# A change to a kernel

A Trainium2 kernel in raw Bass. Each change is traced through the code before it is run; then its result is given, and at the end why.

## The inputs

From the reference program:

~~~python
D_MODEL = 1024
BATCH = 1
SEQ = 256
DEPTH = 1
CHUNK = 64
N_MEM = 256
EPS = 1e-6
SB_HEADS = 8
SB_HEAD_DIM = 64
SB_WIDTH = SB_HEADS * SB_HEAD_DIM
SB_Q_BLOCK = 128
GDN_HEADS = 4
GDN_HEAD_DIM = 128
GDN_WIDTH = GDN_HEADS * GDN_HEAD_DIM
CONV_WIDTH = 4
X_HEADS = 4
X_HEAD_DIM = D_MODEL // X_HEADS
PEER_HEADS = 8
PEER_KEYS = 128
PEER_EXPERTS = PEER_KEYS * PEER_KEYS
PEER_TOPK = 16
PEER_QDIM = 256
PEER_TOKEN_BLOCK = 128
IN_SPLIT_SIZES = (SB_WIDTH, SB_WIDTH, SB_WIDTH, GDN_WIDTH, GDN_WIDTH, GDN_WIDTH, GDN_WIDTH,
                  GDN_HEADS, GDN_HEADS, D_MODEL, D_MODEL)
IN_COLS = 3 * SB_WIDTH + 4 * GDN_WIDTH + 2 * GDN_HEADS + 2 * D_MODEL
GLA_HEADS = 4
GLA_DK = 128
GLA_DV = 128
GLA_LOWRANK = 16
GLA_TAU = 16.0
GLA_QK = GLA_HEADS * GLA_DK
GLA_V = GLA_HEADS * GLA_DV
SGU_GROUPS = 4
SGU_GROUP_DIM = 128
SGU_BLOCK = 128
SGU_W = SGU_GROUPS * SGU_GROUP_DIM
PEER_DKEY = 256
PEER_NKEYS = 128
PEER_EXPERTS_2 = PEER_NKEYS * PEER_NKEYS
def setup_inputs(seed=0):
    out = dict(first_inputs(seed))
    for name, value in second_inputs(seed + 1).items():
        if name != "x":
            out[name + "_2"] = value
    return out
def setup_inputs(seed=0):
    import zlib
    import numpy as np
    out = dict(_drawn_inputs(seed))
    spreads = {}
    factors = {'g_cross': 3.327,
     'g_mem': 2.79,
     'gla_norm_g_2': 67.424,
     'sgu_ln_g_2': 154.462,
     'sgu_ln_b_2': 156.218,
     'sgu_b_2': 74.261,
     'g_peer': 3.065,
     'norm2_g_2': 21.175}
    for name, (base, spread) in spreads.items():
        noise = np.random.default_rng([zlib.crc32(name.encode()), seed]).standard_normal(out[name].shape)
        drawn = base * np.exp(spread * noise) if base else spread * noise
        out[name] = __import__('jax').numpy.asarray(drawn.astype(out[name].dtype))
    for name, factor in factors.items():
        out[name] = (out[name] * factor).astype(out[name].dtype)
    return out
~~~

## The kernel

This version passes the check below. Parts that the changes do not touch are left out, as marked.

~~~python
from contextlib import ExitStack
import concourse.bass as bass
from concourse import mybir
ALU = mybir.AluOpType
ACT = mybir.ActivationFunctionType
AX = mybir.AxisListType
F32 = mybir.dt.float32
F32R = mybir.dt.float32r
I32 = mybir.dt.int32
U32 = mybir.dt.uint32
P = 128
S = 256
NT = S // P
D = 1024
KD = D // P
BANK = 512
# ... lines 17 to 25 left out
TAPS = 4
XH, XD = 4, 256
NM = 256
PH, TOPK, NK = 8, 16, 128
LOWRANK = 16
GLA_TAU = 16.0
RAW, SPLIT, PARTS = 4, 2, 2
UNIT_COLS = 2 * P
UNIT = KD * UNIT_COLS
# ... lines 35 to 46 stand in the diff
        self.sem, self.base, self.n = sem, 0, 0
    def up(self, by=1):
        self.n += by
        return by
    def at(self, k):
        return self.base + k
# ... lines 53 to 60 stand in the diff
    def named(self, name):
# ... lines 62 to 71 stand in the diff
    def load_gains(self, sp):
        while self.gains_loaded < min(len(self.gains), self.gains_used + GAIN_SLOTS):
            k = self.gains_loaded
            sig = self.named(f"gain_in{k % GAIN_SLOTS}")
            sp.dma_start(self.gain[:, k % GAIN_SLOTS, :],
                         self.gains[k].partition_broadcast(P)).then_inc(sig.sem, sig.up(16))
            self.gains_loaded += 1
# ... lines 79 to 115 stand in the diff
        return t[:, m % SPLIT, b * n:(b + 1) * n]
    def raw_part(self, m, b):
        n = self.units[m][1] * self.units[m][2] // PARTS
        return self.raw(m)[:, b * n:(b + 1) * n]
    def high(self, act, upto):
# ... lines 121 to 130 stand in the diff
                                      ACT.Copy).then_inc(self.named("weights_high").sem, 1)
            self.high_parts += 1
    def low(self, v, upto):
        while self.low_parts < upto:
            m, b = divmod(self.low_parts, PARTS)
            v.wait_ge(self.named("weights_high").sem, self.low_parts + 1)
            self.nc.vector.tensor_tensor(self.part(self.w_lo, m, b), self.raw_part(m, b), self.part(self.w_hi, m, b).bitcast(F32),
                                         ALU.subtract).then_inc(self.named("weights_low").sem, 1)
            self.low_parts += 1
    def split_weights(self, m):
        kt, cols = self.units[m][1:]
        return tuple(t[:, m % SPLIT, 0:kt * cols].rearrange("p (k n) -> p k n", k=kt) for t in (self.w_hi, self.w_lo))
class Filler:
    def __init__(self, K, src, units, dsts):
        self.K, self.src, self.units, self.dsts = K, src, units, dsts
        self.out = K.named("filled")
        self.out_base, self.chunk, self.evacuations = self.out.n, 0, 0
        done = K.named("projected")
# ... lines 149 to 151 left out
        K = self.K
        ps, mm = K.ps, K.nc.tensor.matmul
        done = K.named("projected")
# ... lines 155 to 161 left out
                pe.wait_ge(K.named("weights_low").sem, PARTS * m + quarter // 2 + 1)
# ... lines 163 to 171 left out
        act.wait_ge(self.K.named("projected").sem, self.K.used_at[self.units[u]])
# ... lines 173 to 175 left out
def stage_setup(K, A):
    nc = K.nc
# ... lines 178 to 185 stand in the diff
            sp.dma_start(K.X[:, :, :], A["x"].rearrange("(t p) d -> p t d", p=P)).then_inc(x_in.sem, x_in.up(16))
# ... lines 187 to 251 left out
        def _(v):
# ... lines 253 to 256 left out
            for b in range(2):
                r = slice(b * CH, (b + 1) * CH)
                for dst, src in ((K.id64, K.ident), (K.up64, K.upper), (K.low64, K.lower)):
                    nc.vector.tensor_copy(dst[r, :], src[r, r]).then_inc(blocks.sem, blocks.up())
                nc.vector.tensor_copy(K.level64[r, :, :], K.level[r, :, r]).then_inc(blocks.sem, blocks.up())
            v.wait_ge(params_out.sem, params_out.at(2))
            nc.vector.memset(K.sgu_wT[CH:P, :, 0:CH], 0.0).then_inc(params_out.sem, params_out.up())
# ... lines 264 to 270 stand in the diff
def stage_norm(K, items, sp_extra=None):
    nc = K.nc
    ps = K.ps
    sq_act, sq_vec, std, inv = K.named("mean_square_act"), K.named("mean_square_vec"), K.named("std"), K.named("inv_std")
    normed, t_ps = K.named("normed"), K.named("transposed_psum")
    t_act, t_vec = K.named("transposed_act"), K.named("transposed_vec")
# ... lines 277 to 341 left out
def cols_jobs(K, units, src, dst, op, engine, arg=None, scale=1.0):
    out, c = [], 0
    for n in units:
        cols = K.units[n][2]
# ... lines 346 to 354 left out
def rows_jobs(K, units, src, dst, op, engine, scale=1.0):
    out, c = [], 0
    for n in units:
        cols = K.units[n][2]
# ... lines 359 to 361 left out
def stage_project(K, jobs, splits=(), split_waits={}, conv=None, norm_next=False, sigmoid=None):
    nc = K.nc
    ps = K.ps
    done, e_act, e_vec, step, wlo, s_hi, s_lo, padded, taps, silu, gate = (K.named(n) for n in (
        "projected", "evacuated_act", "evacuated_vec", "evacuation_step", "weights_low",
        "operand_high", "operand_low", "conv_padded", "conv_taps", "conv_silu", "gate_sigmoid"))
# ... lines 368 to 379 left out
    first = [j for j in range(len(jobs)) if j == 0 or jobs[j][1] != jobs[j - 1][1]]
# ... lines 381 to 387 stand in the diff
            K.load_gains(sp)
            K.reload(sp, prefetch)
# ... lines 390 to 491 left out
def stage_stick_breaking(K, qT, kT, v_rows, o_pair, fill):
    nc = K.nc
    ps = K.ps
    G = 4
    NG = SB_HEADS // G
# ... lines 497 to 503 stand in the diff
        aw = lg
# ... lines 505 to 625 left out
def stage_delta_rule(K, cv, gzT, ba, o_pair, fill, gate, x_rows):
    nc = K.nc
    ps = K.ps
    sg = K.named
    NB = NT * GH
    with ExitStack() as ctx, nc.Block() as block:
        def sb(name, shape, dt=F32):
            return K.sb("gd_" + name, shape, dt, ctx)
# ... lines 634 to 640 left out
        last = fill.units[-1]
# ... lines 642 to 646 left out
        X_, XT, ZT = (sb(n, [P, NT, GH, CH]) for n in ("X", "XT", "ZT"))
# ... lines 648 to 652 left out
        states, scaled = kr, vb[:, 0, :, :]
# ... lines 654 to 666 stand in the diff
            "gd_rhs", "gd_beta_decayed", "gd_solved_psum", "gd_w_psum", "gd_solved", "gd_w", "gd_q_decayed"))
# ... lines 668 to 674 stand in the diff
# ... lines 675 to 1057 left out
def stage_cross_attention(K, qT, kT, v_rows, o_pair):
    nc = K.nc
    ps = K.ps
    sg = K.named
# ... lines 1062 to 1068 stand in the diff
        m_ = K.sb("x_m", [P, NT, XH], ctx=ctx)
# ... lines 1070 to 1117 left out
        def _(act):
# ... lines 1119 to 1124 left out
            for c in range(KD // 2):
                act.wait_ge(o_ps.sem, o_ps.at(c + 1))
                nc.scalar.activation(o_pair[0][:, 2 * c:2 * c + 2, :], ps[:, c, :].rearrange("p (c s) -> p c s", s=S),
                                     ACT.Copy).then_inc(o_out.sem, o_out.up())
    K.end_stage()
def stage_gla_sgu(K, qT, kr, vr, rT, alT, suT, sv, ya_pair, yb_pair, fill):
    nc = K.nc
    ps = K.ps
# ... lines 1133 to 1141 stand in the diff
        zl, lg, ek = (sb(n, [P, NT, GW]) for n in ("z", "lg", "ek"))
        kd = lg
        dc = sb("dc", [P, NT, GH, 2])
        St = sb("S", [P, NCH, GH, P])
# ... lines 1146 to 1262 left out
        def _(act):
# ... lines 1264 to 1297 left out
            for n, (y, pair) in enumerate(((ybT, yb_pair), (yaT, ya_pair))):
                act.wait_ge(y_made.sem, y_made.at(1 + n))
                ac.activation(pair[0][:, :, :], y[:, :, :], ACT.Copy).then_inc(y_high.sem, y_high.up())
            fill.evacuate(act, ACT.Sigmoid)
# ... lines 1302 to 1308 stand in the diff
    HEADS = NT * PH
    ROWS = HEADS * TOPK
    PER_T = PH * TOPK
    FIRST_LAST = ROWS - TOPK
# ... lines 1313 to 1331 stand in the diff
        scores = sb("scores", [P, NT, 2 * PH * NK])
        idx = sb("idx", [P, NT, PH * TOPK], I32)
# ... lines 1334 to 1338 left out
        eq = sb("eq", [P, 2, TOPK, TOPK])
        sel = sb("sel", [P, 2, TOPK])
# ... lines 1341 to 1349 stand in the diff
        hidden, active, weight = (sb(n, [P, 2, TOPK]) for n in ("hidden", "active", "weight"))
        c1 = cand[:, :, :].rearrange("p a b -> p (a b)")
        c2 = cand2[:, :, :].rearrange("p a b -> p (a b)")
# ... lines 1353 to 1373 stand in the diff
        def _(v):
            ve = nc.vector
            def top_k(g, part):
                T, h = divmod(g, PH)
                hs = scores[:, T, h * 2 * NK:(h + 1) * 2 * NK].rearrange("p (a n) -> p a n", a=2)
                def after(n):
# ... lines 1380 to 1386 stand in the diff
                    ve.max(tv[:, 1, 0:8], hs[:, 1, :]).then_inc(tk.sem, 1)
                    after(1)
# ... lines 1389 to 1459 left out
            v.wait_ge(std.sem, std.at(1))
            ve.reciprocal(iv[:, :], sd[:, :]).then_inc(inv.sem, inv.up())
            v.wait_ge(sg(f"gain_in{gain_slot}").sem, 16 * gain_load)
            v.wait_ge(inv.sem, inv.at(1))
# ... lines 1464 to 1481 stand in the diff
                    v.wait_ge(u_in[i % RING].sem, u_in[i % RING].at(16 * (i // RING + 1)))
                    if i >= 2:
# ... lines 1484 to 1499 stand in the diff
                j = FIRST_LAST + s
# ... lines 1501 to 1523 stand in the diff
                nc.scalar.activation(gate[:, g % 2, :], shifted[:, g % SHIFTS, :], ACT.Exp,
                                     accum_out=gsum[:, g % 2:g % 2 + 1]).then_inc(g_exp.sem, 1)
                nc.scalar.activation(K.unread[:, :], K.ones[:, 0:1], gelu).then_inc(ready.sem, 1)
            def tokens_out(T):
                nc.scalar.activation(tokens(T), K.XN[:, T, :], ACT.Copy).then_inc(x_ps.sem, 1)
            nc.scalar.activation(K.XN[:, 0, :], K.X[:, 0, :], ACT.Square, scale=float(D) ** -0.5,
                                 accum_out=ss[:, 0:1]).then_inc(sq_act.sem, sq_act.up())
# ... lines 1531 to 1565 stand in the diff
                act.wait_ge(wts.sem, wts.at(g + 1))
                for s in range(TOPK):
# ... lines 1568 to 1571 left out
                    if n >= DIAGS:
                        act.wait_ge(pe_used.sem, pe_used.at(n - DIAGS + 1))
                    nc.scalar.activation(diag[:, n % DIAGS, :], K.ident[:, :], ACT.Copy,
# ... lines 1575 to 1588 stand in the diff
            def gather_u(i):
# ... lines 1590 to 1686 stand in the diff
    nc = K.nc
# ... lines 1688 to 1694 left out
def program(nc, A, out):
    with ExitStack() as root:
        K = Core(nc, root)
# ... lines 1698 to 1706 stand in the diff
        K.in_chunk = sb("in_chunk", [P, 2, P])
        K.id64, K.up64, K.low64 = (sb(name, [P, CH]) for name in ("id64", "up64", "low64"))
        K.level64 = sb("level64", [P, len(LEVELS), CH])
        K.eps, K.unread = sb("eps", [P, 1]), sb("unread", [P, 1])
        K.iota16i, K.iota16 = sb("iota16i", [P, TOPK], I32), sb("iota16", [P, TOPK])
        K.NPROW = TAPS * 3 * GH + 1 + GH
        K.prow, K.pcol = sb("prow", [64, P]), sb("pcol", [P, 64])
        K.gdn_gain = K.pcol[:, TAPS * 3 * GH:TAPS * 3 * GH + 1]
        K.gla_gain = K.pcol[:, TAPS * 3 * GH + 1:K.NPROW]
        K.wgu = sb("wgu", [LOWRANK, GW])
        K.a_log, K.a_exp, K.dt_bias = sb("a_log", [P, GH]), sb("a_exp", [P, GH]), sb("dt_bias", [P, GH])
        K.sgu_wT = sb("sgu_wT", [P, GH, P])
        K.gains = [A[n] for n in ("g_mix", "g_cross", "g_mem", "g_peer", "g_final", "norm1_g", "norm2_g", "final_g")]
# ... lines 1720 to 1722 left out
        add = K.add_units
        u_conv, u_sb, u_gz, u_ba = add(W1, 3 * SB_W, 3 * GW), add(W1, 0, 3 * SB_W), add(W1, 3 * SB_W + 3 * GW, GW), add(W1, 3 * SB_W + 4 * GW, 2 * GH)
        u_gate1 = add(W1, gates1, 2 * D)
# ... lines 1726 to 1740 stand in the diff
# ... lines 1741 to 1754 left out
        with ExitStack() as c:
# ... lines 1756 to 1767 left out
                        raw = sb("raw", [P, 3 * GH, S + TAPS - 1], ctx=c4)
# ... lines 1769 to 1779 left out
# ... lines 1780 to 1788 stand in the diff
                def loads(sp):
                    sp.dma_start(mem[:, :, :], A["mem"].rearrange("(t p) d -> p t d", p=P)).then_inc(mem_in.sem, mem_in.up(16))
                    sp.dma_start(sk1[:, :, :], A["peer_subkeys"].rearrange("c n d -> n c d")).then_inc(sk_dma.sem, sk_dma.up(16))
# ... lines 1792 to 1802 left out
# ... lines 1803 to 1812 stand in the diff
# ... lines 1813 to 1819 left out
                with ExitStack() as c3:
# ... lines 1821 to 1832 left out
# ... lines 1833 to 1839 stand in the diff
    "x": (S, D), "mem": (NM, D), "g_mix": (D,), "w_in": (D, 3 * SB_W + 4 * GW + 2 * GH + 2 * D),
# ... lines 1841 to 1856 left out
    arrays, A = {}, {}
    for name, shape in _SHAPES.items():
        arrays["in_" + name] = _np.ascontiguousarray(inputs[name]).reshape(shape)
        ap = nc.dram_tensor("in_" + name, shape, F32, kind="ExternalInput").ap()
        A[name if name in _KEEP or not name.endswith("_2") else name[:-2]] = ap
# ... lines 1862 to 1865 left out
~~~

## The check

Each version is built for the chip and then run in the instruction-level simulator with its race detector on. The run must end, and the outputs must be finite and agree with the reference within bounds. A version can fail by a data race, a semaphore race, a deadlock, NaN or inf, wrong values, a read of memory that it has not written, or a refusal by the build. The simulator fills memory that was never written with NaN and refuses most reads of bytes that still belong to an earlier tile.

## Change 1, to the kernel above

~~~diff
--- before.py
+++ after.py
@@ -35,12 +35,11 @@
 CHUNKS = 8
 GAIN_SLOTS = 2
 TK_STEPS, TK_PARTS, TK_SHIFTED = 27, 8, 18
-RING = 8
-LAG = 16
+RING, VRING = 8, 20
+QSTEPS = PH + 1
 DIAGS = 12
 LAST_VEC = [2, 5, 7, 10, 13, 15]
 SHIFTS = 3
-LOW_AT = [3, 8, 18, 34, 50]
 LEVELS = [1, 2, 4, 8, 16, 32]
 class Signal:
     def __init__(self, sem):
@@ -53,8 +52,7 @@
 class Core:
     def __init__(self, nc, ctx):
         self.nc, self.ctx, self.signals, self.names = nc, ctx, {}, {}
-        self.units, self.slot_of, self.loaded, self.load_limit = [], [], 0, 0
-        self.own_arrival, self.raw_query, self.query_ends = {}, None, []
+        self.units, self.loaded, self.load_limit = [], 0, 0
         self.used_at, self.high_parts, self.low_parts, self.reloads = {}, 0, 0, 0
         self.gains, self.gains_loaded, self.gains_used = [], 0, 0
         self.ps = ctx.enter_context(nc.psum_tensor("ps", [P, BANKS, BANK], F32))
@@ -62,10 +60,15 @@
         if name not in self.signals:
             self.signals[name] = Signal(self.ctx.enter_context(self.nc.semaphore(name)))
         return self.signals[name]
-    def sb(self, name, shape, dt=F32, ctx=None):
+    def sb(self, name, shape, dt=F32, ctx=None, side=None):
         n = self.names[name] = self.names.get(name, 0) + 1
         name = name if n == 1 else f"{name}_{n}"
-        return (ctx or self.ctx).enter_context(self.nc.sbuf_tensor(name, shape, dt))
+        return (ctx or self.ctx).enter_context(self.nc.sbuf_tensor(name, shape, dt, side=side))
+    def open_layer(self):
+        layer = ExitStack()
+        self.XNT = tuple(self.sb(n, [P, KD, S], F32R, layer) for n in ("XNT_high", "XNT_low"))
+        self.w_hi, self.w_lo = (self.sb(n, [P, SPLIT, UNIT], F32R, layer) for n in ("w_hi", "w_lo"))
+        return layer
     def end_stage(self):
         for s in self.signals.values():
             s.base = s.n
@@ -79,37 +82,28 @@
     def sqrt_table(self):
         sig = self.named("sqrt_table")
         self.nc.scalar.activation(self.unread[:, :], self.ones[:, 0:1], ACT.Sqrt).then_inc(sig.sem, sig.up())
-    def add_units(self, w, c0, cols, width=UNIT_COLS, ring=None):
+    def add_units(self, w, c0, cols, width=UNIT_COLS):
         kt = w.shape[0] // P
         first = len(self.units)
         for c in range(c0, c0 + cols, width):
             n = min(width, c0 + cols - c)
-            in_ring = ring is None or len(self.units) - first < ring
-            self.slot_of.append(sum(1 for r in self.slot_of if r is not None) if in_ring else None)
             self.units.append((w.rearrange("(k p) n -> p k n", p=P)[:, :, c:c + n], kt, n))
         return list(range(first, len(self.units)))
     def raw(self, m):
         kt, cols = self.units[m][1:]
-        if self.slot_of[m] is None:
-            return self.raw_query[:, 0:kt * cols]
-        return self.wring[:, self.slot_of[m] % RAW, 0:kt * cols]
+        return self.wring[:, m % RAW, 0:kt * cols]
     def load_unit(self, sp):
-        while self.loaded < len(self.units) and self.slot_of[self.loaded] is None:
-            self.loaded += 1
-        if self.loaded >= min(len(self.units), self.load_limit):
+        if self.loaded >= self.load_limit:
             return
         m = self.loaded
         view, kt, _cols = self.units[m]
-        sig = self.named(f"weights_in{self.slot_of[m] % RAW}")
+        sig = self.named(f"weights_in{m % RAW}")
         sp.dma_start(self.raw(m).rearrange("p (k n) -> p k n", k=kt), view).then_inc(sig.sem, 16)
         self.loaded += 1
-    def next_limit(self, after):
-        return min([len(self.units)] + [e for e in self.query_ends if e > after + 1])
     def reload(self, sp, upto):
         while self.reloads < upto:
-            if self.slot_of[self.reloads] is not None:
-                sp.wait_ge(self.named("weights_low").sem, PARTS * (self.reloads + 1))
-                self.load_unit(sp)
+            sp.wait_ge(self.named("weights_low").sem, PARTS * (self.reloads + 1))
+            self.load_unit(sp)
             self.reloads += 1
     def part(self, t, m, b):
         n = self.units[m][1] * self.units[m][2] // PARTS
@@ -121,10 +115,7 @@
         while self.high_parts < upto:
             m, b = divmod(self.high_parts, PARTS)
             if b == 0:
-                if self.slot_of[m] is None:
-                    act.wait_ge(self.named("query_weights_in").sem, self.own_arrival[m])
-                else:
-                    act.wait_ge(self.named(f"weights_in{self.slot_of[m] % RAW}").sem, 16 * (self.slot_of[m] // RAW + 1))
+                act.wait_ge(self.named(f"weights_in{m % RAW}").sem, 16 * (m // RAW + 1))
                 if m >= SPLIT:
                     act.wait_ge(self.named("projected").sem, self.used_at[m - SPLIT])
             self.nc.scalar.activation(self.part(self.w_hi, m, b), self.raw_part(m, b),
@@ -178,8 +169,8 @@
     ps = K.ps
     const = K.named("constants")
     x_in, params_in = K.named("x_in"), K.named("params_in")
-    params_ps, params_out = K.named("params_in_psum"), K.named("params_in_sbuf")
-    chk, blocks = K.named("pool_step"), K.named("diagonal_blocks")
+    params_ps, params_out = K.named("rows_psum"), K.named("rows_out")
+    chk, blocks = K.named("pool_step"), K.named("diagonals")
     with nc.Block() as block:
         @block.sync
         def _(sp):
@@ -264,7 +255,7 @@
         @block.scalar
         def _(act):
             act.wait_ge(params_in.sem, 16 * 7)
-            nc.scalar.activation(K.a_exp[:, :], K.a_log[:, :], ACT.Exp).then_inc(K.named("a_exp_out").sem, K.named("a_exp_out").up())
+            nc.scalar.activation(K.a_exp[:, :], K.a_log[:, :], ACT.Exp).then_inc(K.named("gate_exp").sem, K.named("gate_exp").up())
             act.wait_ge(chk.sem, chk.n)
             K.sqrt_table()
     K.end_stage()
@@ -381,7 +372,7 @@
     last_unit = jobs[-1][1]
     for j, job in enumerate(jobs):
         K.used_at[job[1]] = done.n + j + 1
-    prefetch = min(last_unit + 2, len(K.units))
+    prefetch = min(last_unit + 2, K.load_limit)
     with nc.Block() as block:
         @block.sync
         def _(sp):
@@ -497,7 +488,7 @@
     A, R = G * S, G * (S + P)
     z_ps, z_even, abs_out, sp_done, sp_masked, suffix, a_step, v_exp, masked, o_ps, o_out, o_low = (K.named(n) for n in (
         "att_scores", "sb_even_scores", "sb_abs", "softplus", "sb_softplus_masked", "suffix_psum", "log_step", "att_weights",
-        "sb_weights_masked", "heads_out_psum", "heads_out", "heads_out_low"))
+        "sb_weights_masked", "heads_out_psum", "heads_out", "operand_low"))
     with ExitStack() as ctx, nc.Block() as block:
         lg = K.sb("sb_log", [P, NG, R], ctx=ctx)
         sp_ = K.sb("sb_sp", [P, NG, R], ctx=ctx)
@@ -654,13 +645,13 @@
         q_, k_, v_ = (cv[:, GH * n:GH * (n + 1), :] for n in range(3))
         egq, oT = k_, v_
         rows_ps, rows_out, squares, norm_ps, norm_inv, k_n, q_n = (sg(n) for n in (
-            "gd_rows_psum", "gd_rows", "gd_squares", "gd_norm_psum", "gd_norm_inverse", "gd_k_normalised", "gd_q_normalised"))
+            "rows_psum", "rows_out", "gd_squares", "gd_norm_psum", "inv_std", "normed", "gd_q_normalised"))
         dt_added, gate_exp, softplus, g_step, g_ready, beta_step, beta_rdy, gb_ready = (sg(n) for n in (
-            "gd_dt_added", "gd_gate_exp", "softplus", "gd_g_step", "gd_g", "gd_beta_step", "gd_beta", "gd_g_spread"))
+            "decay_logits", "gate_exp", "softplus", "gd_g_step", "gd_g", "gd_beta_step", "gd_beta", "gd_g_spread"))
         cum_ps, gc_ps, gc_all, cum_out, col_exp, diff_rdy, expo, dec, gc_exp = (sg(n) for n in (
-            "gd_cum_psum", "gd_cum_chunk_psum", "gd_cum_all_psum", "gd_cum", "gd_cum_exp", "gd_difference", "gd_exponents", "decays", "gd_cum_all_exp"))
+            "gd_cum_psum", "gd_cum_chunk_psum", "gd_cum_all_psum", "gd_cum", "cum_exp", "gd_difference", "gd_exponents", "decays", "gd_cum_all_exp"))
         gram_k, gram_q, masks, low_beta, A_rdy, qk_rdy, kt_ps, kt_out = (sg(n) for n in (
-            "gd_gram_k", "gd_gram_q", "gd_masked_gram", "gd_low_beta", "gd_A", "gd_qk", "gd_k_rows_psum", "gd_k_rows"))
+            "gd_gram_k", "gd_gram_q", "gd_masked_gram", "gd_low_beta", "gd_A", "gd_qk", "keys_psum", "keys_out"))
         q_lev, x_first, z_ps, z_out, xT_ps, x_ps, xT_out, x_out = (sg(n) for n in (
             "gd_level_A", "gd_first_x_psum", "gd_z_psum", "gd_z", "gd_xT_psum", "gd_x_psum", "gd_xT", "gd_x"))
         rhs, be_rdy, sol_ps, w_ps, sol_out, w_out, qdec = (sg(n) for n in (
@@ -668,7 +659,7 @@
         ws_ps, v_new, kv_ps, scaled_rdy, state, o_ps, o_out = (sg(n) for n in (
             "gd_ws_psum", "gd_v_new", "kv_psum", "gd_state_scaled", "state", "heads_out_psum", "heads_out"))
         o_sq, on_ps, on_ln, on_inv, o_gain, o_gated, o_high, o_low = (sg(n) for n in (
-            "heads_squares", "heads_norm_psum", "gd_o_norm_ln", "heads_norm_inverse", "gd_o_gain", "gd_o_gated", "heads_out_high", "heads_out_low"))
+            "heads_squares", "heads_norm_psum", "gd_o_norm_ln", "heads_norm_inverse", "gd_o_gain", "gated_out", "operand_high", "operand_low"))
         gated, x_in = sg("gate_sigmoid"), sg("x_in")
         def bc(col, w):
             return col.unsqueeze(len(col.shape)).to_broadcast(list(col.shape) + [w])
@@ -1062,7 +1053,7 @@
     sc = float(XD) ** -0.5
     s_ps, mx, nmx, ex, den, w_rdy, wt_ps, wt_out, o_ps, o_out, o_low = (sg(n) for n in (
         "att_scores", "x_max", "x_neg_max", "softmax_exp", "softmax_inverse_sum", "att_weights", "transposed_psum", "transposed_vec",
-        "heads_out_psum", "heads_out", "heads_out_low"))
+        "heads_out_psum", "heads_out", "operand_low"))
     with ExitStack() as ctx, nc.Block() as block:
         pr = K.sb("x_p", [P, NT, XH, NM], ctx=ctx)
         pT = K.sb("x_pT", [P, NM // P, XH, S], ctx=ctx)
@@ -1133,9 +1124,9 @@
     sg = K.named
     (lo_ps, z_rdy, l_rdy, la_rdy, sfx, kdec, kdr, kv_ps, st, o_ps, o_out, osq, on_ps, on_sd, vs,
      mean, var, lsd, vn_r, mix, y_made, y_high) = (sg(n) for n in (
-         "gl_logits", "gl_z", "log_step", "gl_log_decay", "suffix_psum", "decays", "gl_k_decayed", "kv_psum", "state",
+         "decay_logits", "gl_z", "log_step", "gl_log_decay", "suffix_psum", "decays", "cum_exp", "kv_psum", "state",
          "heads_out_psum", "heads_out", "heads_squares", "heads_norm_psum", "heads_norm_inverse", "evacuation_step",
-         "gl_mean", "mean_square_act", "std", "normed", "gl_mixed", "gl_y", "heads_out_high"))
+         "gl_mean", "mean_square_act", "std", "normed", "gl_mixed", "gated_out", "operand_high"))
     with ExitStack() as ctx, nc.Block() as block:
         def sb(name, shape, dt=F32):
             return K.sb("gl_" + name, shape, dt, ctx)
@@ -1302,7 +1293,7 @@
             K.high(act, PARTS * (f[-1] + 2))
             fill.evacuate(act, ACT.Sigmoid)
     K.end_stage()
-def stage_peer(K, units, wq, sk, nkeys, sk_dma, table_u, table_v, gelu):
+def stage_peer(K, wq, sk, nkeys, sk_dma, table_u, table_v, gelu):
     nc = K.nc
     ps = K.ps
     sg = K.named
@@ -1313,19 +1304,15 @@
     nb = -(-nkeys // 4)
     sq_act, sq_vec, std, inv, normed, t_ps, t_act, t_vec = (sg(n) for n in (
         "mean_square_act", "mean_square_vec", "std", "inv_std", "normed", "transposed_psum", "transposed_act", "transposed_vec"))
-    sk_ps, sk_out, q_out, s_ps, s_out = (sg("key_" + n) for n in ("psum", "T", "query", "scores", "scores_out"))
-    p_in, p_hi, p_lo, done = sg("query_weights_in"), sg("weights_high"), sg("weights_low"), sg("projected")
-    n0 = units[0]
-    for p, m in enumerate(units):
-        K.used_at[m] = done.n + p + 1
-        if p >= 2:
-            K.own_arrival[m] = p_in.n + 16 * (p - 1)
+    sk_ps, sk_out = sg("keys_psum"), sg("keys_out")
+    q_out, s_ps, s_out = (sg("key_" + n) for n in ("query", "scores", "scores_out"))
+    q_in, done = [sg(n) for n in ("first_query_in", "second_query_in", "other_queries_in")], sg("projected")
     u_used, pe_used, vec_used = sg("u_used"), sg("v_used_pe"), sg("v_used_vec")
     u_in = [sg(f"u_in{g}") for g in range(RING)]
-    v_in = [sg(f"v_in{g}") for g in range(RING)]
+    v_in = [sg(f"v_in{g}") for g in range(VRING)]
     tk, picked = sg("topk_step"), sg("experts_picked")
     g_exp, g_inv, act_r, wts, dia, out_r, ready, x_ps = (sg(n) for n in (
-        "softmax_exp", "softmax_inverse_sum", "ex_activated", "ex_weights", "ex_diagonal", "ex_added", "ex_table_ready", "ex_tokens_in_psum"))
+        "softmax_exp", "softmax_inverse_sum", "ex_activated", "ex_weights", "diagonals", "ex_added", "ex_table_ready", "ex_tokens_in_psum"))
     with ExitStack() as ctx, nc.Block() as block:
         def sb(name, shape, dt=F32):
             return K.sb("ex_" + name, shape, dt, ctx)
@@ -1341,9 +1328,9 @@
         shifted = sb("shifted", [P, SHIFTS, TOPK])
         ss, sd, iv = sb("ss", [P, NT]), sb("sd", [P, NT]), sb("iv", [P, NT])
         qT = sb("query", [P, 2, 2, S])
-        K.raw_query = sb("raw_query", [P, UNIT])
+        xT = sb("xT", [P, KD, S])
         ub = K.wring.rearrange("p a b -> p (a b)").rearrange("p (r d) -> p r d", d=D)
-        vbuf = sb("v", [P, RING, D])
+        vbuf = sb("v", [P, VRING, D])
         uj = (sb("uj", [P, D])[:, :], K.XN[:, 0, :])
         diag = sb("diag", [P, DIAGS, P])
         gate, gsum, ginv = sb("gate", [P, 2, TOPK]), sb("gsum", [P, 2]), sb("ginv", [P, 2])
@@ -1353,21 +1340,29 @@
         gain_slot, gain_load = K.gains_used % GAIN_SLOTS, K.gains_used // GAIN_SLOTS + 1
         def tokens(T):
             return ps[:, 2 * NT + 2 * T:2 * NT + 2 * T + 2, :].rearrange("p b c -> p (b c)")
+        def query_weights(p):
+            if p < 2:
+                flat = K.wring[:, p, :]
+            else:
+                flat = vbuf[:, RING + 2 * (p - 2):RING + 2 * (p - 1), :].rearrange("p r d -> p (r d)")
+            return flat.rearrange("p (k n) -> p k n", k=KD)
+        def step(k):
+            return (0, k, k + 1) if k < NT else (k - 1, 0, NT)
+        def query_bank(k):
+            return k if k < NT else 6 + k % 2
         def on_vector(j):
             return j >= FIRST_LAST and j - FIRST_LAST in LAST_VEC
         def on_tensor(j):
             return j if j < FIRST_LAST else FIRST_LAST + sum(1 for i in range(FIRST_LAST, j) if not on_vector(i))
         def v_arrived(eng, j):
-            eng.wait_ge(v_in[j % RING].sem, v_in[j % RING].at(16 * (j // RING + 1)))
+            eng.wait_ge(v_in[j % VRING].sem, v_in[j % VRING].at(16 * (j // VRING + 1)))
         @block.sync
         def _(sp):
             K.load_gains(sp)
-            for p in range(2, PH):
-                if p > 2:
-                    sp.wait_ge(p_lo.sem, PARTS * (n0 + p))
-                sp.dma_start(K.raw(n0 + p).rearrange("p (k n) -> p k n", k=KD), K.units[n0 + p][0]).then_inc(p_in.sem, 16)
+            for p in range(PH):
+                sp.dma_start(query_weights(p), wq.rearrange("(k p) n -> p k n", p=P)[:, :, p * UNIT_COLS:(p + 1) * UNIT_COLS]
+                             ).then_inc(q_in[min(p, 2)].sem, 16)
             sp.wait_ge(u_used.sem, u_used.at(ROWS))
-            K.reloads, K.load_limit = units[-1] + 1, K.next_limit(units[-1])
             for _n in range(RAW):
                 K.load_unit(sp)
         @block.vector
@@ -1380,7 +1375,7 @@
                     v.wait_ge(tk.sem, tk.at(TK_STEPS * g + n))
                 if part == 0:
                     if T == 0:
-                        v.wait_ge(s_out.sem, s_out.at(h + 1))
+                        v.wait_ge(s_out.sem, s_out.at(h + 2 if h else 1))
                     if g:
                         v.wait_ge(picked.sem, picked.at(g))
                     ve.max(tv[:, 0, 0:8], hs[:, 0, :]).then_inc(tk.sem, 1)
@@ -1464,18 +1459,12 @@
             for T in range(NT):
                 ve.scalar_tensor_tensor(out=K.XN[:, T, :], in0=K.X[:, T, :], scalar=iv[:, T:T + 1], in1=K.gain[:, gain_slot, :],
                                         op0=ALU.mult, op1=ALU.mult).then_inc(normed.sem, normed.up())
-            for j in range(2 * NT):
-                T, half = divmod(j, 2)
-                v.wait_ge(t_act.sem, t_act.at(j + 1))
-                hi, lo = (x[:, half * 4:half * 4 + 4, T * P:(T + 1) * P] for x in K.XNT)
-                ve.tensor_tensor(lo, ps[:, j, :].rearrange("p (k t) -> p k t", k=4), hi.bitcast(F32),
-                                 ALU.subtract).then_inc(t_vec.sem, t_vec.up())
-            K.low(v, PARTS * (n0 + 2))
+            for T in range(NT):
+                v.wait_ge(t_ps.sem, t_ps.at(2 * T + 2))
+                ve.tensor_copy(xT[:, 4:8, T * P:(T + 1) * P],
+                               ps[:, 2 * NT + 2 * T + 1, :].rearrange("p (k t) -> p k t", k=4)).then_inc(t_vec.sem, t_vec.up())
             for part in range(TK_PARTS):
                 top_k(0, part)
-            K.low(v, PARTS * (n0 + 3))
-            for part in range(TK_PARTS):
-                top_k(1, part)
             for g in range(HEADS):
                 for s in range(TOPK):
                     i = g * TOPK + s
@@ -1484,16 +1473,17 @@
                         v.wait_ge(u_used.sem, u_used.at(i - 1))
                     if i % PER_T == 0:
                         v.wait_ge(x_ps.sem, x_ps.at(g // PH + 1))
-                    ve.scalar_tensor_tensor(out=uj[i % 2], in0=ub[:, i % RING, :], scalar=1.0, in1=tokens(g // PH),
+                    ve.scalar_tensor_tensor(out=uj[i % 2], in0=ub[:, (i + 4) % RING, :], scalar=1.0, in1=tokens(g // PH),
                                             op0=ALU.mult, op1=ALU.mult, accum_out=hidden[:, g % 2, s:s + 1]).then_inc(u_used.sem, 1)
                     if s == 0 and g:
                         weigh(g - 1)
-                    elif g + 2 < HEADS and 1 <= s <= TK_PARTS:
-                        top_k(g + 2, s - 1)
                     elif g == PH + 2 and s == TOPK - 2:
                         add_tokens(0)
-                    if i in LOW_AT:
-                        K.low(v, PARTS * (n0 + 4 + LOW_AT.index(i)))
+                    for at, n in ((1, 1), (13, 2), (22, 3)):
+                        if 0 <= i - at < TK_PARTS:
+                            top_k(n, i - at)
+                    if g >= 2 and g + 2 < HEADS and 1 <= s <= TK_PARTS:
+                        top_k(g + 2, s - 1)
             weigh(HEADS - 1)
             v.wait_ge(wts.sem, wts.at(HEADS))
             for n, s in enumerate(LAST_VEC):
@@ -1501,23 +1491,25 @@
                 v_arrived(v, j)
                 if n:
                     v.wait_ge(vec_used.sem, vec_used.at(n))
-                ve.scalar_tensor_tensor(out=K.X[:, NT - 1, :], in0=vbuf[:, j % RING, :], scalar=weight[:, (HEADS - 1) % 2, s:s + 1],
+                ve.scalar_tensor_tensor(out=K.X[:, NT - 1, :], in0=vbuf[:, j % VRING, :], scalar=weight[:, (HEADS - 1) % 2, s:s + 1],
                                         in1=K.X[:, NT - 1, :], op0=ALU.mult, op1=ALU.add).then_inc(vec_used.sem, 1)
             v.wait_ge(vec_used.sem, vec_used.at(len(LAST_VEC)))
             add_tokens(NT - 1)
         @block.scalar
         def _(act):
-            def high(p):
-                K.high(act, PARTS * (n0 + p + 1))
-            def query(p):
-                act.wait_ge(done.sem, done.at(p + 1))
-                if p >= 2:
-                    act.wait_ge(s_ps.sem, s_ps.at(p - 1))
-                nc.scalar.activation(qT[:, p % 2, :, :], ps[:, 6 + p % 2, :].rearrange("p (c t) -> p c t", c=2),
+            def query(k):
+                _p, t0, t1 = step(k)
+                act.wait_ge(done.sem, done.at(k + 1))
+                if k >= 2:
+                    act.wait_ge(s_ps.sem, s_ps.at(k - 1))
+                nc.scalar.activation(qT[:, k % 2, :, t0 * P:t1 * P],
+                                     ps[:, query_bank(k), :].rearrange("p (c t) -> p c t", c=2)[:, :, t0 * P:t1 * P],
                                      ACT.Copy).then_inc(q_out.sem, 1)
-            def scored(p):
-                act.wait_ge(s_ps.sem, s_ps.at(p + 1))
-                nc.scalar.activation(scores[:, :, 2 * p * NK:2 * (p + 1) * NK], ps[:, 2 + p % 2, :].rearrange("p (t c) -> p t c", t=NT),
+            def scored(k):
+                p, t0, t1 = step(k)
+                act.wait_ge(s_ps.sem, s_ps.at(k + 1))
+                nc.scalar.activation(scores[:, t0:t1, 2 * p * NK:2 * (p + 1) * NK],
+                                     ps[:, 2 + k % 2, :].rearrange("p (t c) -> p t c", t=NT)[:, t0:t1, :],
                                      ACT.Copy).then_inc(s_out.sem, 1)
             def gate_exp(g):
                 act.wait_ge(tk.sem, tk.at(TK_STEPS * g + TK_SHIFTED))
@@ -1531,35 +1523,28 @@
             act.wait_ge(sq_act.sem, sq_act.at(1))
             act.wait_ge(sq_vec.sem, sq_vec.at(NT - 1))
             nc.scalar.activation(sd[:, :], ss[:, :], ACT.Sqrt, bias=K.eps[:, 0:1]).then_inc(std.sem, std.up())
-            high(0)
-            for j in range(2 * NT):
-                T, half = divmod(j, 2)
-                act.wait_ge(t_ps.sem, t_ps.at(j + 1))
-                nc.scalar.activation(K.XNT[0][:, half * 4:half * 4 + 4, T * P:(T + 1) * P],
-                                     ps[:, j, :].rearrange("p (k t) -> p k t", k=4), ACT.Copy).then_inc(t_act.sem, t_act.up())
-            high(1)
             for b in range(nb):
                 k = min(4, nkeys - 4 * b)
                 act.wait_ge(sk_ps.sem, sk_ps.at(1))
-                nc.scalar.activation(sk[:, 4 * b:4 * b + k, :], ps[:, 4 + b, 0:k * P].rearrange("p (k n) -> p k n", k=k),
+                nc.scalar.activation(sk[:, 4 * b:4 * b + k, :], ps[:, b, 0:k * P].rearrange("p (k n) -> p k n", k=k),
                                      ACT.Copy).then_inc(sk_out.sem, sk_out.up())
-            act.wait_ge(sk_out.sem, sk_out.at(nb))
-            tokens_out(0)
+            for T in range(NT):
+                act.wait_ge(t_ps.sem, t_ps.at(2 * T + 1))
+                nc.scalar.activation(xT[:, 0:4, T * P:(T + 1) * P], ps[:, 2 * NT + 2 * T, :].rearrange("p (k t) -> p k t", k=4),
+                                     ACT.Copy).then_inc(t_act.sem, t_act.up())
             query(0)
             scored(0)
-            high(2)
+            act.wait_ge(t_act.sem, t_act.at(1))
+            act.wait_ge(t_vec.sem, t_vec.at(1))
+            tokens_out(0)
             query(1)
             scored(1)
             gate_exp(0)
-            high(3)
-            query(2)
-            scored(2)
-            high(4)
-            query(3)
-            scored(3)
-            high(5)
-            query(4)
-            scored(4)
+            for k in range(2, QSTEPS):
+                query(k)
+                scored(k)
+            act.wait_ge(q_out.sem, q_out.at(QSTEPS))
+            tokens_out(1)
             for g in range(HEADS):
                 act.wait_ge(u_used.sem, u_used.at(TOPK * (g + 1)))
                 nc.scalar.activation(active[:, g % 2, :], hidden[:, g % 2, :], gelu).then_inc(act_r.sem, 1)
@@ -1575,14 +1560,6 @@
                                          scale=weight[:, g % 2, s:s + 1]).then_inc(dia.sem, 1)
                 if g + 1 < HEADS:
                     gate_exp(g + 1)
-                if 5 + g < PH:
-                    if 6 + g < PH:
-                        high(6 + g)
-                    query(5 + g)
-                    scored(5 + g)
-                elif 5 + g == PH:
-                    act.wait_ge(q_out.sem, q_out.at(PH))
-                    tokens_out(1)
             K.sqrt_table()
         @block.gpsimd
         def _(pool):
@@ -1590,97 +1567,103 @@
                 g, s = divmod(i, TOPK)
                 if s == 0:
                     pool.wait_ge(picked.sem, picked.at(g + 1))
-                if i == 0:
-                    pool.wait_ge(p_lo.sem, PARTS * (n0 + 2))
+                if 4 <= i < RING:
+                    pool.wait_ge(done.sem, done.at(i // 2))
                 if i >= RING:
                     pool.wait_ge(u_used.sem, u_used.at(i - RING + 1))
-                nc.gpsimd.indirect_dma_start(ub[:, i % RING, :], None, table_u, bass.IndirectOffsetOnAxis(
+                nc.gpsimd.indirect_dma_start(ub[:, (i + 4) % RING, :], None, table_u, bass.IndirectOffsetOnAxis(
                     ap=idx[:, g // PH, i % PER_T:i % PER_T + 1], axis=0)).then_inc(u_in[i % RING].sem, 16)
             def gather_v(j):
-                if j >= RING:
-                    if on_vector(j - RING):
-                        pool.wait_ge(vec_used.sem, vec_used.at(LAST_VEC.index(j - RING - FIRST_LAST) + 1))
+                if RING <= j < VRING:
+                    pool.wait_ge(done.sem, done.at(j // 2))
+                if j >= VRING:
+                    if on_vector(j - VRING):
+                        pool.wait_ge(vec_used.sem, vec_used.at(LAST_VEC.index(j - VRING - FIRST_LAST) + 1))
                     else:
-                        pool.wait_ge(pe_used.sem, pe_used.at(on_tensor(j - RING) + 1))
-                nc.gpsimd.indirect_dma_start(vbuf[:, j % RING, :], None, table_v, bass.IndirectOffsetOnAxis(
-                    ap=idx[:, j // PER_T, j % PER_T:j % PER_T + 1], axis=0)).then_inc(v_in[j % RING].sem, 16)
-            for i in range(LAG):
+                        pool.wait_ge(pe_used.sem, pe_used.at(on_tensor(j - VRING) + 1))
+                nc.gpsimd.indirect_dma_start(vbuf[:, j % VRING, :], None, table_v, bass.IndirectOffsetOnAxis(
+                    ap=idx[:, j // PER_T, j % PER_T:j % PER_T + 1], axis=0)).then_inc(v_in[j % VRING].sem, 16)
+            for i in range(RING):
                 gather_u(i)
-            for i in range(LAG, ROWS):
+            for j in range(RING):
+                gather_v(j)
+            j = RING
+            for i in range(RING, ROWS):
                 gather_u(i)
-                gather_v(i - LAG)
-            for j in range(ROWS - LAG, ROWS):
+                if not (VRING <= i < VRING + TOPK or i >= ROWS - TOPK) or i % 2:
+                    gather_v(j)
+                    j += 1
+            for j in range(j, ROWS):
                 gather_v(j)
         @block.tensor
         def _(pe):
             mm = nc.tensor.matmul
-            def query(p):
-                hi, lo = K.split_weights(n0 + p)
-                pe.wait_ge(p_hi.sem, PARTS * (n0 + p + 1))
-                if p >= 2:
-                    pe.wait_ge(q_out.sem, q_out.at(p - 1))
+            def query(k):
+                p, t0, t1 = step(k)
+                w = query_weights(p)
+                if k == 0:
+                    pe.wait_ge(q_in[0].sem, q_in[0].at(16))
+                    pe.wait_ge(sk_out.sem, sk_out.at(nb))
+                elif k == NT:
+                    pe.wait_ge(q_in[1].sem, q_in[1].at(16))
+                elif k == NT + 1:
+                    pe.wait_ge(q_in[2].sem, q_in[2].at(16 * (PH - 2)))
+                pe.wait_ge(t_act.sem, t_act.at(min(k + 1, NT)))
+                pe.wait_ge(t_vec.sem, t_vec.at(min(k + 1, NT)))
+                if k >= 4:
+                    pe.wait_ge(q_out.sem, q_out.at(k - 1))
                 for c in range(2):
                     for i in range(KD):
-                        for m, x in enumerate(K.XNT):
-                            mm(ps[:, 6 + p % 2, c * S:(c + 1) * S], hi[:, i, c * P:(c + 1) * P], x[:, i, :],
-                               start=c == 0 and i == 0 and m == 0, stop=False, skip_group_check=True)
-                pe.wait_ge(p_lo.sem, PARTS * (n0 + p + 1))
-                for c in range(2):
-                    for i in range(KD):
-                        last = mm(ps[:, 6 + p % 2, c * S:(c + 1) * S], lo[:, i, c * P:(c + 1) * P], K.XNT[0][:, i, :],
-                                  start=False, stop=i == KD - 1, skip_group_check=True)
+                        last = mm(ps[:, query_bank(k), c * S + t0 * P:c * S + t1 * P], w[:, i, c * P:(c + 1) * P],
+                                  xT[:, i, t0 * P:t1 * P], start=c == 0 and i == 0, stop=i == KD - 1, skip_group_check=True)
                 last.then_inc(done.sem, 1)
-            def score(p):
-                pe.wait_ge(q_out.sem, q_out.at(p + 1))
-                if p >= 2:
-                    pe.wait_ge(s_out.sem, s_out.at(p - 1))
-                for T in range(NT):
+            def score(k):
+                p, t0, t1 = step(k)
+                pe.wait_ge(q_out.sem, q_out.at(k + 1))
+                if k >= 2:
+                    pe.wait_ge(s_out.sem, s_out.at(k - 1))
+                for T in range(t0, t1):
                     for c in range(2):
                         at = (T * 2 + c) * NK
-                        last = mm(ps[:, 2 + p % 2, at:at + NK], qT[:, p % 2, c, T * P:(T + 1) * P], sk[:, (2 * p + c) % nkeys, :],
+                        last = mm(ps[:, 2 + k % 2, at:at + NK], qT[:, k % 2, c, T * P:(T + 1) * P], sk[:, (2 * p + c) % nkeys, :],
                                   start=True, stop=True)
                 last.then_inc(s_ps.sem, 1)
             pe.wait_ge(sk_dma.sem, sk_dma.at(0))
             for n in range(nkeys):
-                last = nc.tensor.transpose(ps[:, 4 + n // 4, (n % 4) * P:(n % 4 + 1) * P], sk[:, n, :], K.ident[:, :])
+                last = nc.tensor.transpose(ps[:, n // 4, (n % 4) * P:(n % 4 + 1) * P], sk[:, n, :], K.ident[:, :])
             last.then_inc(sk_ps.sem, sk_ps.up())
             for j in range(2 * NT):
                 T, half = divmod(j, 2)
                 pe.wait_ge(normed.sem, normed.at(T + 1))
                 for k in range(4):
-                    last = nc.tensor.transpose(ps[:, j, k * P:(k + 1) * P], K.XN[:, T, (half * 4 + k) * P:(half * 4 + k + 1) * P],
+                    last = nc.tensor.transpose(ps[:, 2 * NT + j, k * P:(k + 1) * P], K.XN[:, T, (half * 4 + k) * P:(half * 4 + k + 1) * P],
                                                K.ident[:, :])
                 last.then_inc(t_ps.sem, t_ps.up())
-            pe.wait_ge(t_vec.sem, t_vec.at(2 * NT))
-            pe.wait_ge(sk_out.sem, sk_out.at(nb))
-            for p in range(5):
-                query(p)
-                score(p)
+            for k in range(QSTEPS):
+                query(k)
+                score(k)
             for j in range(ROWS):
-                g, s = divmod(j, TOPK)
-                if 5 + g < PH and s == TOPK // 2:
-                    query(5 + g)
-                if 5 + g < PH and s == TOPK // 2 + 2:
-                    score(5 + g)
                 if on_vector(j):
                     continue
                 T, n = j // PER_T, on_tensor(j)
                 pe.wait_ge(dia.sem, dia.at(n + 1))
                 v_arrived(pe, j)
                 if j == PER_T:
-                    pe.wait_ge(s_out.sem, s_out.at(PH))
+                    pe.wait_ge(s_out.sem, s_out.at(QSTEPS))
                 ends = j == PER_T - 1 or n == ROWS - len(LAST_VEC) - 1
                 for c in range(2):
-                    last = mm(ps[:, 2 * T + c, :], diag[:, n % DIAGS, :], vbuf[:, j % RING, c * BANK:(c + 1) * BANK],
+                    last = mm(ps[:, 2 * T + c, :], diag[:, n % DIAGS, :], vbuf[:, j % VRING, c * BANK:(c + 1) * BANK],
                               start=j % PER_T == 0, stop=ends)
                 last.then_inc(pe_used.sem, 1)
         for sig, by in ((tk, TK_STEPS * HEADS), (picked, HEADS), (u_used, ROWS), (pe_used, ROWS - len(LAST_VEC)),
                         (vec_used, len(LAST_VEC)), (dia, ROWS - len(LAST_VEC)), (out_r, NT), (x_ps, NT), (g_exp, HEADS), (g_inv, HEADS),
-                        (act_r, HEADS), (wts, HEADS), (ready, HEADS), (p_in, 16 * (PH - 2)),
-                        (done, PH), (q_out, PH), (s_ps, PH), (s_out, PH)):
+                        (act_r, HEADS), (wts, HEADS), (ready, HEADS), (q_in[0], 16), (q_in[1], 16), (q_in[2], 16 * (PH - 2)),
+                        (done, QSTEPS), (q_out, QSTEPS), (s_ps, QSTEPS), (s_out, QSTEPS)):
             sig.up(by)
-        for sig in u_in + v_in:
+        for sig in u_in:
             sig.up(16 * ROWS // RING)
+        for n, sig in enumerate(v_in):
+            sig.up(16 * len(range(n, ROWS, VRING)))
     K.gains_used += 1
     K.end_stage()
 def stage_store(K, out):
@@ -1698,9 +1681,7 @@
         sb = K.sb
         K.X = sb("X", [P, NT, D])
         K.XN = sb("XN", [P, NT, D])
-        K.XNT = (sb("XNT_high", [P, KD, S], F32R), sb("XNT_low", [P, KD, S], F32R))
         K.wring = sb("wring", [P, RAW, UNIT])
-        K.w_hi, K.w_lo = sb("w_hi", [P, SPLIT, UNIT], F32R), sb("w_lo", [P, SPLIT, UNIT], F32R)
         K.gain = sb("gain", [P, GAIN_SLOTS, D])
         K.ident, K.ones, K.neg_ones, K.neg_tri, K.upper, K.lower, K.same = (
             sb(name, [P, P]) for name in ("ident", "ones", "neg_ones", "neg_tri", "upper", "lower", "same"))
@@ -1726,15 +1707,13 @@
         u_up1 = add(A["w_sb_up"], 0, D, BANK), add(A["w_gdn_up"], 0, D, BANK)
         u_mix = add(A["w_mix_out"], 0, D)
         u_cq, u_ckv, u_co = add(A["w_cq"], 0, D), add(A["w_ckv"], 0, 2 * D), add(A["w_co"], 0, D)
-        u_pq1 = add(A["w_pq"], 0, 2 * D, ring=2)
         u_q2, u_k2, u_v2, u_r2 = (add(W2, n * GW, GW) for n in range(4))
         u_al, u_su, u_sv = add(W2, 4 * GW, P, P), add(W2, 4 * GW + LOWRANK, GW), add(W2, 5 * GW + LOWRANK, GW)
         u_gate2 = add(W2, gates2, GW) + add(W2, gates2 + D, D) + add(W2, gates2 + GW, GW)
         u_up2 = add(A["w_branch_a"], 0, D, BANK), add(A["w_branch_b"], 0, D, BANK)
         u_out2 = add(A["w_out"], 0, D)
-        u_pq2 = add(A["peer_wq"], 0, 2 * D, ring=2)
-        K.query_ends = [u_pq1[2], u_pq2[2]]
-        K.load_limit = K.next_limit(0)
+        K.load_limit = u_q2[0]
+        layer = K.open_layer()
         with ExitStack() as c:
             K.sgu_raw = sb("sgu_raw", [P, GH, P], ctx=c)
             K.level = sb("level", [P, len(LEVELS), P], ctx=c)
@@ -1780,9 +1759,9 @@
             merge(u_up1, u_mix, o_sb, o_g, gA, gB, gB)
         sk_dma, mem_in, rows_dma = K.named("keys_in"), K.named("mem_in"), K.named("second_rows_in")
         with ExitStack() as c:
-            sk2 = sb("sk2", [P, 2, P], ctx=c)
+            sk2 = sb("sk2", [P, 2, P], ctx=c, side="right")
             first_keys = ExitStack()
-            sk1 = sb("sk1", [P, 2 * PH, P], ctx=first_keys)
+            sk1 = sb("sk1", [P, 2 * PH, P], ctx=first_keys, side="right")
             with ExitStack() as c2:
                 qT, kT, memN = sb("xa_q", [P, KD, S], ctx=c2), sb("xa_k", [P, KD, S], ctx=c2), sb("memN", [P, NT, D], ctx=c2)
                 vr = memN
@@ -1803,10 +1782,13 @@
                 pair = K.XNT
                 stage_cross_attention(K, qT, kT, vr, pair)
                 stage_project(K, rows_jobs(K, u_co, pair, K.X, "add", "V"), norm_next=True)
-            stage_peer(K, u_pq1, A["w_pq"], sk1, 2 * PH, sk_dma, A["peer_u"], A["peer_v"], ACT.Gelu)
+            layer.close()
+            K.load_limit = len(K.units)
+            stage_peer(K, A["w_pq"], sk1, 2 * PH, sk_dma, A["peer_u"], A["peer_v"], ACT.Gelu)
+            first_keys.close()
+            layer = K.open_layer()
             stage_norm(K, [(K.X, K.XN, None)])
             K.X, K.XN = K.XN, K.X
-            first_keys.close()
             with ExitStack() as c2:
                 K.bgate, K.ln_g, K.ln_b, K.sgu_bias = (sb(n, [P, GW], ctx=c2) for n in ("bgate", "ln_g", "ln_b", "sgu_bias"))
                 def second_rows(sp):
@@ -1833,7 +1815,8 @@
                     fill = Filler(K, K.XNT, u_gate2[2:8], [gates[:, c:c + 2, :] for c in (8, 10, 12, 14, 4, 6)])
                     stage_gla_sgu(K, q2, k2, v2, r2, al, su, sv, ya, yb, fill)
                 merge(u_up2, u_out2, ya, yb, gA, gB, gB)
-            stage_peer(K, u_pq2, A["peer_wq"], sk2, 2, sk_dma, A["peer_u_2"], A["peer_v_2"], ACT.Gelu_apprx_tanh)
+            layer.close()
+            stage_peer(K, A["peer_wq"], sk2, 2, sk_dma, A["peer_u_2"], A["peer_v_2"], ACT.Gelu_apprx_tanh)
         stage_norm(K, [(K.X, K.XN, None)])
         stage_store(K, out)
 _SHAPES = {
~~~

### Trace

1. Hunks in order.
- Constants: `RING, VRING = 8, 20`, `QSTEPS = 9`; `LAG` and `LOW_AT` go.
- Core: `slot_of`, `next_limit` and the query units go. Ring slot and arrival count become `m % RAW` and `m // RAW + 1`. `sb` gets `side`; `open_layer` holds XNT, w_hi and w_lo.
- Setup, stick-breaking, delta, cross-attention and GLA: semaphore renames only.
- Project: `prefetch` is capped by `load_limit`.
- Peer: query weights go straight into wring slots 0-1 and vbuf rows 8-19. fp32 `xT`, nine query steps, new PSUM bank map, ub rows rotated by 4, new gather order, top-k moved.
- Program: no query units, layer closed around both peer stages, keys on the right side.

2. Space in peer. Old: raw_query 8 KiB, vbuf 32, XNT 16, w_hi and w_lo 32, together 88 KiB. New: xT 8 and vbuf 80, together 88 KiB. The peak is unchanged. On the left, `layer` is topmost when `layer.close()` runs, since c2 has exited and the keys lie on the right. On the right, sk1 lies after sk2 and closes first. Both orders nest.

3. Does the weight ring still count? Let N = `u_q2[0]`. For u_co, last_unit+2 = N+1, so prefetch = N; reloads and loads both stop at N, and no load is in flight into wring at peer entry. Peer then loads N..N+3 after `u_used.at(ROWS)`, when every ub row has been read. The next reload waits for unit N's low parts and loads N+4, the same slot. Arrival values 16*(m//4+1) stay continuous. `used_at[N-2]` belongs to u_co and has been reached. In the second peer loaded equals len(units), so `load_unit` returns. The unseen project lines presumably take `prefetch`, as the printed reload does.

4. Do gathers overwrite query weights too early? wring slot 0 is ub rows 0,1; slot 1 is rows 2,3. i=0..3 write rows 4..7, which hold no query. i=4,5 write rows 0,1 after `done.at(2)`: steps 0 and 1, both p=0. i=6,7 write rows 2,3 after `done.at(3)`: step 2, p=1. For vbuf, p=2 is rows 8,9, read at k=3; j=8 waits `done.at(4)`. p=7 is rows 18,19, read at k=8; j=19 waits 9. Every trip matches.

5. Are the weights in before PE reads them? k=0 waits q_in[0] at 16, k=2 waits q_in[1] at 16, k=3 waits q_in[2] at 96. Six DMAs share that last semaphore, but only the full total is waited for, which cannot be met early.

6. PSUM banks.
- Key transposes use 0-3; `sk_out.at(nb)` guards query(0).
- Token transposes use 4+j: ACT reads 4 and 6, DVE reads 5 and 7, each after its own t_ps count.
- Query k=0,1 use banks 0,1; k=2 uses 6 and k=3 uses 7, after t_act and t_vec reach 2. k=4 returns to 6 after `q_out.at(3)`, covering k=2. k=8 waits q_out 7, covering k=6.
- Scores use 2+k%2, guarded by `s_out.at(k - 1)`; key banks 2,3 were already copied.
- tokens_out(0) writes 4,5 after `t_act.at(1)` and `t_vec.at(1)`. tokens_out(1) writes 6,7 after `q_out.at(QSTEPS)`; the DVE read of 7 precedes through PE's t_vec wait.
- Outputs use 0,1, whose query copies PE has already waited for, then 2,3 after `s_out.at(QSTEPS)`.

7. Written bits: each query step sets start only at c=0, i=0, clearing its bank. The c=1 columns, at c*256+t0*128, then overwrite and accumulate. Per the Trainium skill's PSUM page, first_mm on the first matmul with disjoint columns is the sound idiom. Operands w and xT are both fp32 in SBUF, 128 columns stationary and at most 256 moving: legal.

8. qT: step k fills slot k%2 after `s_ps.at(k - 1)`, when score k-2 has read it. Scores fill T0 and T1 of head 0 at k=0,1, then head p at k=p+1. Top-k's wait is 1 for h=0 and h+2 otherwise: head 1 waits 3, head 7 waits 9. T=1 heads come after head 7 on DVE and inherit 9.

9. Does XN survive? `uj[1]` overwrites XN[:,0] at i=1. i=0 waits `x_ps.at(1)`, after ACT's read, and ACT had t_act and t_vec at 1, so the T=0 transposes are complete.

10. Is there a wait cycle with top-k delayed? top_k(1) runs at i=1..8, needed by u(16); top_k(2) at 13..20, needed by u(32); top_k(3) at 22..29, needed by u(48); top_k(4) at 33..40, needed by u(64). ACT does all nine query steps after gate_exp(0) alone, which needs only head 0's first scores.

11. Pool order: i=8..19 issue v(8..19). i=20..35 issue v only on odd i, so v(20) follows u(21). v(20) needs pe_used 1, hence weigh(0) at i=16, already supplied. After 35, j = i-8: v(36) follows u(44) and needs weigh(1) at i=32. In general j=16g+20 comes at i=16g+28, beyond 16(g+1). At i>=240, eight more bring j to 240, and the tail ends at 255. v(255) waits on j=235, a tensor row, so the DVE branch is never reached. No cycle appears.

12. Ring counts: u(8) reuses row 4 after `u_used.at(1)`, i=0 in row 4. v(j) reuses its row after j-20 was consumed and thus landed. v_in ends at 16*len(range(n,256,20)): 13 trips for n<16, 12 otherwise, matching `v_arrived`. Peer bulk counts use 9 for done, q_out, s_ps and s_out, and 96 for q_in[2].

13. Do merged names clash within one stage? In delta, GLA and peer, rows_out, normed, keys_out, diagonals, gated_out and operand_high each occur once among the printed lists; `end_stage` rebases them. Semaphores: 13 names saved, 14 added, net one more. The total cannot be formed from the printed lines.

14. Interleaving weigh(0) into top_k(2) at i=16 touches unseen bodies. Top-k keeps its own count `tk`, and weigh writes the `ginv` and weight buffers; printed lines show no shared temporary.

15. Weighing: no fault was found. The riskiest new access is the expert gather over vbuf rows 8-19 while they hold query weights, closed by `pool.wait_ge(done.sem, done.at(j // 2))`. Remaining risk lies in unseen project and weigh lines and in the semaphore total. The forecast is a pass.

Verdict before the run: it passes the check (chance of passing: 82 in 100).

### Result

The version passed the check. It also gave the right result on a Trainium2 chip.

## Why change 1 passed

A near version failed with a data race:

~~~text
PsumBankConflict: PSUM bank conflict (core 0): PE WRITE(ps) and the earlier Activation READ(ps) both use PSUM bank 0, partitions 0-31, and nothing orders them: the earlier instruction is Activation instruction #225 and engine PE is only synchronized with Activation instructions through #224.
Prior Instruction I-6349 : ACT Activation wait:S[keys_psum]>=3 out=[dt.float32@sk1_set:[[2048, 128], [1, 512]]] in=[dt.float32@ps_set:[[4096, 128], [1, 512]], 0, 1, 0] func=ActivationFunctionType.Copy  update:S[keys_out]++1
[cut]
~~~

From that version to this one:

~~~diff
--- before.py
+++ after.py
@@ -1631,5 +1631,5 @@
             pe.wait_ge(sk_dma.sem, sk_dma.at(0))
             for n in range(nkeys):
-                last = nc.tensor.transpose(ps[:, 4 + n // 4, (n % 4) * P:(n % 4 + 1) * P], sk[:, n, :], K.ident[:, :])
+                last = nc.tensor.transpose(ps[:, n // 4, (n % 4) * P:(n % 4 + 1) * P], sk[:, n, :], K.ident[:, :])
             last.then_inc(sk_ps.sem, sk_ps.up())
             for j in range(2 * NT):
@@ -1637,5 +1637,5 @@
                 pe.wait_ge(normed.sem, normed.at(T + 1))
                 for k in range(4):
-                    last = nc.tensor.transpose(ps[:, j, k * P:(k + 1) * P], K.XN[:, T, (half * 4 + k) * P:(half * 4 + k + 1) * P],
+                    last = nc.tensor.transpose(ps[:, 2 * NT + j, k * P:(k + 1) * P], K.XN[:, T, (half * 4 + k) * P:(half * 4 + k + 1) * P],
                                                K.ident[:, :])
                 last.then_inc(t_ps.sem, t_ps.up())
~~~

The change moves the peer stage's PSUM map. ACT copies keys from `ps[:, b, 0:k * P]`, banks 0-3 for sixteen keys, and tokens leave banks 4-7. PE's token transposes wait only for `normed`, which DVE raises after the `std` instruction; nothing there waits for the key copies. Disjoint banks are therefore what protects them: keys go to `ps[:, n // 4, ...]`, tokens to `ps[:, 2 * NT + j, ...]`, that is 4 to 7. Bank 0 is next written by query(0), after `pe.wait_ge(sk_out.sem, sk_out.at(nb))`.

The near version still wrote keys to `4 + n // 4` and tokens to bank `j`, while ACT read at the new places. The message names ACT's read of `ps` at offset 0, 512 columns, into `sk1`: the first key copy, #225. PE was synchronized only through #224, likely the `ACT.Sqrt` that makes `std`. The PE write is likely token transpose j = 0. Wrong keys and tokens would have followed too (not run).

The rule is in the message and on the PSUM skill page: two engines on one bank and quadrant need an order, or a collision error follows on the chip when they access it at once.

The trace in hindsight. The forecast was right. Step 6 decided it: "Key transposes use 0-3" and "Token transposes use 4+j" give the separation that the near version lacked, though it did not say that PE's `normed` wait leaves the key copies unordered.

Step 10 is false in "ACT does all nine query steps after gate_exp(0) alone". query(0) and query(1) precede gate_exp(0); `range(2, QSTEPS)` leaves seven after it. The absence of a cycle still holds.

The other counts hold on recount: 88 KiB, 96, 13 or 12 trips, v(255) on 235, and net one semaphore more.

Step 3 rested partly on left-out project lines, step 14 on the unseen weigh body, and step 13 left the semaphore total open. The pass settles these for this build and run.

To carry over. When a change moves the PSUM banks that one engine reads, check that every producer moved with them, and that a producer which waits only on another engine's semaphore does not write a bank whose reads it has not waited for.
